# Hybrid transformer layer: modulation, pooling branch, delta-rule attention and gated FFN

A Trainium2 kernel in Tile, and a series of changes to it. Each change is traced through the code, then its result is given.

The layer normalizes 1152 tokens into eight hi/lo tile pairs, and `gemm` multiplies them in float32r as three matmuls per step, in three chunks of 384 columns. A generator, `gemm_stream`, supplies PE work: `fill(ns)` advances it by an estimated time and `until(name)` advances it to a mark, so that gate preparation and the delta-rule steps interleave with projections. Nearly all working tiles share tag "s" of the pool `slots` with 33 slots of 1160 columns, while PSUM is split into five buffers of tag "d" and three of tag "g". Deferred elementwise work waits in the queue `bg`, from which each `gemm` step pops one entry. Modulation rows and gate cumulative sums pass through the DRAM tiles `grow_d` and `gc_d`, and the framework orders accesses to each tile by their dependencies.

## The inputs

The reference program's inputs, by name, type and shape:

~~~text
x_prompt: float32 [1, 128, 1024]
x_sample: float32 [1, 1024, 1024]
state_delta: float32 [1, 1, 2, 4, 128, 128]
c: float32 [1, 1024]
c_ctx: float32 [1024]
w_mod: float32 [1, 1024, 6144]
b_mod: float32 [1, 6144]
g_pre_mix: float32 [1, 1024]
g_post_mix: float32 [1, 1024]
g_pre_ffn: float32 [1, 1024]
g_post_ffn: float32 [1, 1024]
w_in: float32 [1, 1024, 4624]
conv_w: float32 [1, 5, 1536]
a_log: float32 [1, 2, 4]
dt_bias: float32 [1, 2, 4]
g_onorm: float32 [1, 128]
w_a_proj: float32 [1, 512, 1024]
w_pool: float32 [1, 4, 128, 128]
pool_scale: float32 [1, 512]
w_b_proj: float32 [1, 512, 1024]
w_o: float32 [1, 1024, 1024]
w_up: float32 [1, 1024, 5632]
w_down: float32 [1, 2816, 1024]
~~~

## The kernel

This version passes the check below. Parts that the changes do not touch are left out, as marked.

~~~python
from collections import deque
from contextlib import ExitStack
import numpy as np
import concourse.bass as bass
import concourse.tile as tile
from concourse import mybir
from concourse._compat import with_exitstack
F32 = mybir.dt.float32
F32R = mybir.dt.float32r
AF = mybir.ActivationFunctionType
ALU = mybir.AluOpType
PSUM = bass.MemoryType.PSUM
DRAM = bass.MemoryType.DRAM
P = 128
D = 1024
T_CTX = 128
T_LAT = 1024
T = T_CTX + T_LAT
NT = T // P
CH = 384
NCH = T // CH
H = 4
NFF = 22
GRID_W = 64
GRID_H = T_LAT // GRID_W
WINDOWS = (2, 4, 8, 16)
SL = 1160
EPS = 1e-6
SCALE = 128.0 ** -0.5
F_TR, F_GK, F_D1, F_SUB, F_D2, F_M, F_S1, F_S2, F_S3 = 500, 500, 5500, 850, 5500, 1000, 300, 600, 400
OFF_QKV, OFF_Z, OFF_AB, OFF_U, OFF_GA, OFF_GB = 0, 1536, 2048, 2064, 2576, 3600
C_ID, C_SU, C_SL, C_NU, C_NL, C_SEL = [P * i for i in range(6)]
NCONST = C_SEL + 2
C_U, C_L, C_ONE = 0, P, 2 * P
def tokpos(t):
    return t if t < T_CTX else t + 2
# ... lines 37 to 48 left out
    def counts(n, w):
        t = np.arange(n)
        return np.clip(t + w - w // 2, 0, n) - np.clip(t - w // 2, 0, n)
# ... lines 52 to 62 left out
def hybrid_layer(ctx: ExitStack, tc: tile.TileContext, ins, outs, dbg=None):
    nc = tc.nc
    PE, DVE, ACT, POOL, SP = nc.tensor, nc.vector, nc.scalar, nc.gpsimd, nc.sync
    I = ins
    y_ctx, y_lat, new_state = outs
    const = ctx.enter_context(tc.tile_pool(name="const", bufs=1))
    slots = ctx.enter_context(tc.tile_pool(name="slots", bufs=33))
    wts = ctx.enter_context(tc.tile_pool(name="wts", bufs=2))
    tmp = ctx.enter_context(tc.tile_pool(name="tmp", bufs=4))
    ps = ctx.enter_context(tc.tile_pool(name="ps", bufs=3, space=PSUM))
    dram = ctx.enter_context(tc.tile_pool(name="dram", bufs=1, space=DRAM))
    uid = [0]
    def slot(dtype=F32, name="s"):
        uid[0] += 1
        return slots.tile([P, SL], dtype, tag="s", name=f"{name}{uid[0]}")
    def small(shape, tag, bufs=4, dtype=F32):
        uid[0] += 1
        return tmp.tile(shape, dtype, tag=tag, bufs=bufs, name=f"{tag}{uid[0]}")
    def psd(name="d"):
        uid[0] += 1
        return ps.tile([P, 512], F32, tag="d", bufs=5, name=f"{name}{uid[0]}")
    def psg(name="g"):
        uid[0] += 1
        return ps.tile([P, 512], F32, tag="g", bufs=3, name=f"{name}{uid[0]}")
    def v3(ap, a, b, o=0):
        return ap[:, o:o + a * b].rearrange("p (a b) -> p a b", b=b)
    def bc_mid(ap, n):
        return ap.rearrange("p (o n) -> p o n", o=1).to_broadcast([ap.shape[0], n, ap.shape[1]])
    def bc_last(ap, n):
        return ap.rearrange("p (n o) -> p n o", o=1).to_broadcast([ap.shape[0], ap.shape[1], n])
# ... lines 93 to 96 left out
    def w_load():
# ... lines 98 to 102 left out
        t = wts.tile([P, 1024], F32, tag="raw", bufs=2, name=f"wraw{i}")
# ... lines 104 to 111 left out
    def w_split():
# ... lines 113 to 119 left out
        hi = wts.tile([P, 1024], F32R, tag="hi", bufs=2, name=f"whi{i}")
        lo = wts.tile([P, 1024], F32R, tag="lo", bufs=2, name=f"wlo{i}")
# ... lines 122 to 124 left out
    def w_get():
        i = wstate["used"]
        while wstate["split"] <= i:
            w_split()
        wstate["used"] += 1
        return wsplit.pop(i)
    def w_ahead():
        while wstate["split"] <= wstate["used"] and wstate["split"] < len(wq):
            w_split()
        while wstate["raw"] < wstate["split"] + 2 and wstate["raw"] < len(wq):
            w_load()
    def split(src, hi, lo):
        ACT.activation(out=hi, in_=src, func=AF.Copy)
        DVE.tensor_tensor(out=lo, in0=src, in1=hi.bitcast(F32), op=ALU.subtract)
# ... lines 139 to 168 left out
    def rstd_cols(ss, n):
        x = small([P, 16], "rsx", 2)[:, 0:n]
        DVE.tensor_scalar(out=x, in0=ss, scalar1=1.0 / D, scalar2=EPS, op0=ALU.mult, op1=ALU.add)
        return sqrt_cols(x, n, True)
    def sumsq(src, acc):
        j = slot(name="junk")
        n = src.shape[-1]
        ACT.activation(out=j[:, 0:n], in_=src, func=AF.Square, accum_out=acc)
    def dump(name, src):
        if dbg is not None and name in dbg:
            SP.dma_start(out=dbg[name], in_=src)
    with tc.manual_schedule():
        cst = const.tile([P, NCONST], F32, name="cst")
# ... lines 182 to 189 left out
        def vload(name, src):
            nonlocal r
            n = src.shape[0]
            SP.dma_start(out=vrow[r:r + n], in_=src)
            vpos[name] = r
            r += n
        mod_src = I["w_mod"][0]
        def mod_load(v, n):
            tiles = []
            for kp in range(4):
                t = slot(name="wm")
                c0 = v * D + n * 512
                SP.dma_start(out=t[:, 0:D].rearrange("p (k n) -> p k n", k=2),
                             in_=mod_src[2 * kp * P:(2 * kp + 2) * P, c0:c0 + 512].rearrange("(k p) n -> p k n", p=P))
                tiles.append(t)
            return tiles
        def x_src(t):
            return I["x_prompt"][0] if t == 0 else I["x_sample"][0][(t - 1) * P:t * P]
        def x_load(c):
            out = []
            for t in range(3 * c, 3 * c + 3):
                x = slot(name="x")
                SP.dma_start(out=x[:, 0:D], in_=x_src(t))
                out.append(x)
            return out
        wm_t = []
        def wm_load():
            s, v, kk = len(wm_t) // 4, 1 - len(wm_t) // 2 % 2, len(wm_t) % 2
            t = slot(name="wm")
            c0 = v * D + s * 256
            SP.dma_start(out=t[:, 0:D].rearrange("p (k n) -> p k n", k=4),
                         in_=mod_src[kk * 512:(kk + 1) * 512, c0:c0 + 256].rearrange("(k p) n -> p k n", p=P))
            wm_t.append(t)
# ... lines 223 to 238 left out
        def wcol(src, off, nk, n=P):
            wq.append((src[:, :, off:off + n], (P, nk, n)))
        GORD = (3, 2, 1, 0)
        gates = [(kind, m) for m in range(8) for kind in "ba"]
        GATES = (gates[0:3], gates[3:6], gates[6:10], gates[10:16])
# ... lines 244 to 264 left out
        PH = 2
        NPH = NFF // PH
# ... lines 267 to 282 left out
        cT = const.tile([P, 8, 32], F32, name="cT")
        POOL.memset(cT, 0.0)
        DVE.tensor_copy(out=cT[:, :, 0:2], in_=pt[:, 0:16].rearrange("p (c k) -> p k c", c=2))
        vcol = const.tile([P, nvec], F32, name="vcol")
        ccol = const.tile([P, 60], F32, name="ccol")
        sc1b = const.tile([P, 8], F32, name="sc1b")
        def vectors():
            pt = psd("vt")
            PE.transpose(pt[:, 0:nvec], vrow[0:nvec], ident[0:nvec, 0:nvec])
            ACT.copy(out=vcol, in_=pt[:, 0:nvec])
            PE.transpose(pt[:, P:P + 60], crw, ident[0:60, 0:60])
            ACT.copy(out=ccol, in_=pt[:, P:P + 60])
            b = vpos["b_mod"] + 8
            DVE.tensor_scalar(out=sc1b, in0=vcol[:, b:b + 8], scalar1=1.0, scalar2=None, op0=ALU.add)
        pad = [const.tile([P, 1158], F32, name=f"pad{i}") for i in range(2)]
# ... lines 298 to 302 left out
        def vc(name, i):
            return vcol[:, vpos[name] + i:vpos[name] + i + 1]
        def mod_half(part, n, tiles):
            if True:
                pm = psd("mod")
                for k in range(8):
                    g = 32 * (k % 4)
                    PE.matmul(pm[g:g + 32, :], cT[:, k, :], tiles[k // 2][:, (k % 2) * 512:(k % 2 + 1) * 512],
                              start=(k < 4), stop=(k >= 4), tile_position=(0, g))
                DVE.tensor_copy(out=part[:, n * 512:(n + 1) * 512], in_=pm)
        def mod_cols(v, part, out):
            pm = psd("modc")
            for k in range(8):
                PE.matmul(pm[:, 2 * k:2 * k + 2], part[:, k * P:(k + 1) * P], cst[:, C_SEL:C_SEL + 2],
                          start=True, stop=True)
            b = vcol[:, vpos["b_mod"] + 8 * v:vpos["b_mod"] + 8 * v + 8]
            DVE.tensor_tensor(out=out, in0=pm[:, 0:16].rearrange("p (k c) -> p c k", c=2),
                              in1=bc_mid(b, 2), op=ALU.add)
        grow_d = dram.tile([4, D], F32, name="grow_d")
        def mod_rows(v, part, g_name, slot_i):
            ga, gb = slot(name="gra")[0:2, 0:D], slot(name="grb")[0:2, 0:D]
            SP.dma_start(out=ga, in_=I["b_mod"][0:1, v * D:(v + 1) * D].to_broadcast([2, D]))
            SP.dma_start(out=gb, in_=I[g_name].to_broadcast([2, D]))
            for n in range(2):
                pm = psd("modr")
                PE.matmul(pm[0:2, :], cst[:, C_SEL:C_SEL + 2], part[:, n * 512:(n + 1) * 512], start=True, stop=True)
                cs = slice(n * 512, (n + 1) * 512)
                DVE.tensor_tensor(out=ga[:, cs], in0=pm[0:2, :], in1=ga[:, cs], op=ALU.add)
                DVE.tensor_tensor(out=ga[:, cs], in0=ga[:, cs], in1=gb[:, cs], op=ALU.mult)
            SP.dma_start(out=grow_d[2 * slot_i:2 * slot_i + 2, :], in_=ga)
        A1 = const.tile([P, 2, 8], F32, name="A1")
        B1 = const.tile([P, 2, 8], F32, name="B1")
        A2 = const.tile([P, 2, 8], F32, name="A2")
        B2 = const.tile([P, 2, 8], F32, name="B2")
        def make_A(A, gname):
            g = vcol[:, vpos[gname]:vpos[gname] + 8]
            DVE.tensor_scalar(out=A, in0=A, scalar1=1.0, scalar2=None, op0=ALU.add)
            DVE.tensor_tensor(out=A, in0=A, in1=bc_mid(g, 2), op=ALU.mult)
        stat = const.tile([P, 6, 16], F32, name="stat")
        def x_norm(c):
            for i in range(3):
                sumsq(xt[c][i][:, 0:D], stat[:, 0, 3 * c + i:3 * c + i + 1])
            rs = rstd_cols(stat[:, 0, 3 * c:3 * c + 3], 3)
            for i in range(3):
                DVE.tensor_scalar(out=xt[c][i][:, 0:D], in0=xt[c][i][:, 0:D], scalar1=rs[:, i:i + 1], scalar2=None,
                                  op0=ALU.mult)
        def mod_slice(s):
            part = slot(name="part")[:, 0:512]
            pm = psd("mod")
            ks = slice(2 * s, 2 * s + 2)
# ... lines 353 to 358 left out
            for _ in range(4):
                if len(wm_t) < 16:
                    wm_load()
            DVE.tensor_copy(out=part, in_=pm)
            yield
            for j in range(4):
                PE.matmul(pm[:, 2 * j:2 * j + 2], part[:, j * P:(j + 1) * P], cst[:, C_SEL:C_SEL + 2],
                          start=True, stop=True)
            sc, sh = (pm[:, 4 * i:4 * i + 4].rearrange("p (k c) -> p c k", c=2) for i in range(2))
            g, b = vpos["g_pre_mix"] + 2 * s, vpos["b_mod"] + 2 * s
# ... lines 369 to 373 left out
        h_lo = [slot(F32R, "hl") for _ in range(8)]
        def norm_tile(c, xs, A, B, k, hi, lo):
            pt = psd("xT")
            for i in range(3):
                PE.transpose(pt[:, i * P:(i + 1) * P], xs[i][:, k * P:(k + 1) * P], ident)
            for a, b, cond in ([(0, P, 0), (P, CH, 1)] if c == 0 else [(0, CH, 1)]):
                split_scaled(pt[:, a:b], A[:, cond, k:k + 1], B[:, cond, k:k + 1], hi[:, a:b], lo[:, a:b])
        def norm_steps(c, xs, A, B, dst):
            for k in range(8):
                norm_tile(c, xs, A, B, k, *dst(k))
                yield
        bg = deque()
        def flush_bg():
            while bg:
                bg.popleft()()
        def gemm(nk, act, evac, m=P, w=None, chunks=range(NCH)):
            hi, lo = w or w_get()
            for c in chunks:
                pt = psg()
                o = pt[0:m, 0:CH]
                for k in range(nk):
                    a_hi, a_lo = act(k, c)
                    wh, wl = hi[:, k * m:(k + 1) * m], lo[:, k * m:(k + 1) * m]
                    PE.matmul(o, wh, a_hi, start=(k == 0), stop=False)
                    PE.matmul(o, wh, a_lo, start=False, stop=False)
                    PE.matmul(o, wl, a_hi, start=False, stop=(k == nk - 1))
                    if c == 0 and k == 1 and w is None:
                        w_ahead()
                    if bg:
                        bg.popleft()()
                    yield 490
                evac(c, o)
        def h_at(k, c):
            return h_hi[k][:, c * CH:(c + 1) * CH], h_lo[k][:, c * CH:(c + 1) * CH]
        def conv_task(dst, m):
            pb = pad[pad_i[0] % 2]
            pad_i[0] += 1
            def evac(c, o):
                if c == 0:
                    ACT.copy(out=pb[:, 2:130], in_=o[:, 0:128])
                    ACT.copy(out=pb[:, 132:388], in_=o[:, 128:384])
                else:
                    ACT.copy(out=pb[:, 4 + c * CH:4 + (c + 1) * CH], in_=o)
            yield from gemm(8, h_at, evac)
            w = [ccol[:, t * 12 + m:t * 12 + m + 1] for t in range(5)]
            n = 1154
            ACT.activation(out=dst[:, 0:n], in_=pb[:, 0:n], func=AF.Copy, scale=w[0])
            def tap(t):
                DVE.scalar_tensor_tensor(out=dst[:, 0:n], in0=pb[:, t:t + n], scalar=w[t], in1=dst[:, 0:n],
                                         op0=ALU.mult, op1=ALU.add)
            def tap_pool(t):
                x = slot(name="tap")
                POOL.tensor_scalar(out=x[:, 0:n], in0=pb[:, t:t + n], scalar1=w[t], scalar2=None, op0=ALU.mult)
                POOL.tensor_tensor(out=dst[:, 0:n], in0=dst[:, 0:n], in1=x[:, 0:n], op=ALU.add)
            for t in range(1, 5):
                bg.append(lambda t=t: (tap_pool if m < 4 and m else tap)(t))
            bg.append(lambda: silus.append(dst) if m < 4 and m else
                      ACT.activation(out=dst[:, 0:n], in_=dst[:, 0:n], func=AF.Silu))
        silus = []
        def silu_pending():
            while silus:
                t = silus.pop()
                ACT.activation(out=t[:, 0:1154], in_=t[:, 0:1154], func=AF.Silu)
        yb_hi = [None] * 4
# ... lines 438 to 440 left out
        def window_sum(q, x, y, n, w, pos, out):
            p = w // 2
            a, b = x, y
            v = 2
            while v <= w:
                r = w // 2 - v // 2
                s, e = p - r, p + n + r
# ... lines 448 to 453 left out
        def pool_group(g, u, eng, queue):
            w = WINDOWS[g]
            p = w // 2
            def q(f, **kw):
                queue.append(lambda: getattr(eng, f)(**kw))
            rcb = slot(name="rc")
            s = slot(name="plS")
# ... lines 461 to 463 left out
            def pads(v, lo, hi):
                queue.append(lambda: eng.memset(lo, 0.0))
                queue.append(lambda: eng.memset(hi, 0.0))
# ... lines 467 to 469 left out
            LW = GRID_W + w
# ... lines 471 to 477 left out
            LH = GRID_H + w
            grid = v3(s, GRID_H, GRID_W, T_CTX)
            for half in range(2):
# ... lines 481 to 484 left out
                q("tensor_copy", out=va[:, p:p + GRID_H, :], in_=grid[:, :, cs])
                window_sum(q, va, vb, GRID_H, w, lambda t, a, b: t[:, a:b, :], grid[:, :, cs])
            q("tensor_tensor", out=s[:, 0:T], in0=s[:, 0:T], in1=rcb[:, 0:T], op=ALU.mult)
            q("tensor_tensor", out=s[:, 0:T], in0=s[:, 0:T], in1=u[:, 0:T], op=ALU.subtract)
            d_raw[g] = s
            if eng is DVE:
                queue.append(lambda: pool_split(g))
        def pool_split(g):
            s = d_raw.pop(g)
            hi, lo = slot(F32R, "dh"), slot(F32R, "dl")
            split(s[:, 0:T], hi[:, 0:T], lo[:, 0:T])
            d_act[g] = (hi, lo)
        def u_task(g, early=None):
            u = slot(name="u")
            def evac(c, o):
                ACT.copy(out=u[:, c * CH:(c + 1) * CH], in_=o)
            if early is None:
                yield from gemm(8, h_at, evac)
            else:
                w, acc = early
                for c, o in enumerate(acc):
                    evac(c, o)
                w_ahead()
                if len(acc) < NCH:
                    yield from gemm(8, h_at, evac, w=w, chunks=range(len(acc), NCH))
            if g == 3:
                now = deque()
                pool_group(g, u, POOL, now)
                while now:
                    now.popleft()()
            else:
                pool_group(g, u, DVE, bg)
        abt = []
        def ab_task():
            abt.append(slot(name="ab"))
            abs_ = abt[0][0:16]
            def evac(c, o):
                ACT.copy(out=abs_[:, c * CH:(c + 1) * CH], in_=o)
            yield from gemm(8, h_at, evac, m=16)
        gcol = {}
        gc_d = dram.tile([72, P], F32, name="gc_d")
        def gate_prep(fill):
            pt = psd("abT")
            abs_ = abt.pop()[0:16]
            for c in range(NT):
                PE.transpose(pt[:, c * 16:(c + 1) * 16], abs_[:, c * P:(c + 1) * P], ident[0:16, 0:16])
            dtb = const.tile([P, 8], F32, name="dtb")
            alg = const.tile([P, 8], F32, name="alg")
            SP.dma_start(out=dtb, in_=I["dt_bias"].rearrange("o d h -> o (d h)").to_broadcast([P, 8]))
            SP.dma_start(out=alg, in_=I["a_log"].rearrange("o d h -> o (d h)").to_broadcast([P, 8]))
            ab = pt[:, 0:144].rearrange("p (c j) -> p j c", j=16)
            def col(name):
                t = const.tile([P, 72], F32, name=name)
                gcol[name] = t
                return t
            def w3(t):
                return t.rearrange("p (j c) -> p j c", c=NT)
            xa, ax, e, s2, q, t1 = (slot(name="gp") for _ in range(6))
            xa, ax, e, s2, q, t1 = (t[:, 0:72] for t in (xa, ax, e, s2, q, t1))
            beta = col("beta")
            fill(1500)
            DVE.tensor_tensor(out=w3(xa), in0=ab[:, 0:8, :], in1=bc_last(dtb, NT), op=ALU.add)
            ACT.activation(out=w3(beta), in_=ab[:, 8:16, :], func=AF.Sigmoid)
            DVE.scalar_tensor_tensor(out=ax, in0=xa, scalar=-1.0, in1=xa, op0=ALU.mult, op1=ALU.max)
            ACT.activation(out=e, in_=ax, func=AF.Exp, scale=-1.0)
            DVE.tensor_scalar(out=t1, in0=e, scalar1=2.0, scalar2=None, op0=ALU.add)
            DVE.reciprocal(out=q, in_=t1)
            DVE.tensor_tensor(out=t1, in0=q, in1=e, op=ALU.mult)
            DVE.tensor_tensor(out=s2, in0=t1, in1=t1, op=ALU.mult)
            n_terms = 9
            DVE.tensor_scalar(out=q, in0=s2, scalar1=1.0 / (2 * n_terms + 1), scalar2=None, op0=ALU.mult)
            for i in range(n_terms - 1, 0, -1):
                DVE.scalar_tensor_tensor(out=q, in0=q, scalar=1.0 / (2 * i + 1), in1=s2, op0=ALU.add, op1=ALU.mult)
            DVE.scalar_tensor_tensor(out=q, in0=q, scalar=1.0, in1=t1, op0=ALU.add, op1=ALU.mult)
            DVE.tensor_scalar(out=xa, in0=xa, scalar1=0.0, scalar2=None, op0=ALU.max)
            DVE.scalar_tensor_tensor(out=q, in0=q, scalar=2.0, in1=xa, op0=ALU.mult, op1=ALU.add)
            ACT.activation(out=alg, in_=alg, func=AF.Exp)
            DVE.tensor_scalar(out=alg, in0=alg, scalar1=-1.0, scalar2=None, op0=ALU.mult)
            DVE.tensor_tensor(out=w3(q), in0=w3(q), in1=bc_last(alg, NT), op=ALU.mult)
            fill(4000)
            pc = psd("gc")
            sums = slot(name="sums")
            SP.dma_start(out=sums[:, 0:3 * P], in_=I["sums"])
            PE.matmul(pc[:, 0:36], sums[:, C_U:C_U + P], q[:, 0:36], start=True, stop=True)
            PE.matmul(pc[:, 36:72], sums[:, C_L:C_L + P], q[:, 36:72], start=True, stop=True)
            PE.matmul(pc[:, 72:144], sums[:, C_ONE:C_ONE + P], q, start=True, stop=True)
            gc = col("gc")
            DVE.tensor_copy(out=gc, in_=pc[:, 0:72])
            DVE.tensor_tensor(out=t1, in0=pc[:, 72:144], in1=gc, op=ALU.subtract)
            ACT.activation(out=col("egc"), in_=gc, func=AF.Exp)
            ACT.activation(out=col("edl"), in_=t1, func=AF.Exp)
            ACT.activation(out=col("egl"), in_=pc[:, 72:144], func=AF.Exp)
            DVE.tensor_scalar(out=col("negc"), in0=gcol["egc"], scalar1=-1.0, scalar2=None, op0=ALU.mult)
            fill(1500)
            pr = psd("gcT")
            PE.transpose(pr[0:72, 0:P], gc, ident)
            gr = slot(name="gr")
            DVE.tensor_copy(out=gr[0:72, 0:P], in_=pr[0:72, 0:P])
            SP.dma_start(out=gc_d, in_=gr[0:72, 0:P])
        ya_hi, ya_lo = [None] * 4, [None] * 4
        def ya_load(k):
            s = slot(name="yr")
            SP.dma_start(out=s[:, 0:T], in_=ya_d[k])
            ya_hi[k], ya_lo[k] = slot(F32R, "yah"), slot(F32R, "yal")
            bg.append(lambda: split(s[:, 0:T], ya_hi[k][:, 0:T], ya_lo[k][:, 0:T]))
        sw_d = dram.tile([2, NT, 4, 32, 32], F32, name="sw_d")
        sx_d = dram.tile([2, NT, 4, 32, 32], F32, name="sx_d")
        ya_d = dram.tile([H, P, T], F32, name="ya_d")
        mb_d = dram.tile([8, P, T], F32, name="mb_d")
        sg_d = dram.tile([8, P, T], F32, name="sg_d")
        xn_d = dram.tile([T, D], F32, name="xn_d")
        D_next = {}
        def decay(h):
            out = []
            for d in range(2):
                t = slot(name="D")
                o = (d * 4 + h) * NT
                SP.dma_start(
                    out=v3(t, NT, P),
                    in_=gc_d[o:o + NT].rearrange("(o c) n -> o c n", o=1).to_broadcast([P, NT, P]),
                )
                cm = C_NU if d == 0 else C_NL
                POOL.tensor_tensor(out=v3(t, NT, P), in0=v3(t, NT, P), in1=bc_last(gcol["gc"][:, o:o + NT], P),
                                   op=ALU.subtract)
                POOL.tensor_tensor(out=v3(t, NT, P), in0=v3(t, NT, P), in1=bc_mid(cst[:, cm:cm + P], NT), op=ALU.add)
                out.append(t)
            D_next[h] = out
        def decay_exp(h, d):
            t = D_next[h][d]
            ACT.activation(out=t[:, 0:T], in_=t[:, 0:T], func=AF.Exp)
        def delta_head(h, qC, kC, vC, fill, prev_final):
            def tk(t, c):
                o = tokpos(c * P)
                return t[:, o:o + P]
            def gcs(name, d, c=None):
                o = (d * 4 + h) * NT
                return gcol[name][:, o:o + NT] if c is None else gcol[name][:, o + c:o + c + 1]
# ... lines 622 to 625 left out
            IN = D_next[h]
# ... lines 627 to 661 left out
            W = [slot(name="W") for _ in range(2)]
# ... lines 663 to 674 left out
            WD = slot(name="WD")
# ... lines 676 to 682 left out
            WB, XB = slot(name="WB"), slot(name="XB")
# ... lines 684 to 702 left out
            X = [slot(name="X") for _ in range(2)]
# ... lines 704 to 707 left out
            XT = v3(XT64, NT, 64)
            POOL.memset(XT64[:, 0:NT * 64], 0.0)
            XS = slot(name="XS")
# ... lines 711 to 798 left out
            S = [None, None]
# ... lines 800 to 804 left out
            def late_o():
                while late:
                    late.pop(0)()
# ... lines 808 to 824 left out
            def step(cf, cb):
# ... lines 826 to 828 left out
                def half(t, d):
                    return t[:, d * P:(d + 1) * P]
# ... lines 831 to 877 left out
                for d in range(2):
                    c = cc[d]
                    PE.matmul(half(p5, d), IN[d][:, c * P:(c + 1) * P], v1[d], start=True, stop=True)
                for d in range(2):
                    late.append(lambda d=d, c=cc[d], a=half(p4, d) if p4 is not None else None, b=half(p5, d):
                                update_o(d, c, a, b))
                fill(F_S3)
            step(0, 0)
            if h + 1 < H:
                decay(h + 1)
            for t in range(8):
                step(1 + t, 8 - t)
                if h == H - 1 and t in (3, 6):
                    ya_load(t // 3 - 1)
                if h + 1 < H and t in (2, 5):
                    decay_exp(h + 1, t // 4)
            late_o()
# ... lines 895 to 898 left out
            def final():
# ... lines 900 to 902 left out
                DVE.tensor_scalar(out=ms, in0=ms, scalar1=1.0 / P, scalar2=EPS, op0=ALU.mult, op1=ALU.add)
                ro = sqrt_cols(ms, NT, True)
                DVE.tensor_tensor(out=ro, in0=ro, in1=nq, op=ALU.mult)
                POOL.tensor_tensor(out=v3(oa, NT, P), in0=v3(oa, NT, P), in1=bc_last(ro, P), op=ALU.mult)
# ... lines 907 to 910 left out
                for c in range(NCH):
# ... lines 912 to 917 left out
                    if h == H - 1:
                        cs = slice(c * CH, (c + 1) * CH)
                        split(ya[:, cs], ya_hi[h][:, cs], ya_lo[h][:, cs])
                    fill(500)
                if h < H - 1:
                    SP.dma_start(out=ya_d[h], in_=ya[:, 0:T])
                dump(f"ya{h}", ya[:, 0:T])
            return final()
        def run(g):
            for _ in g:
                pass
        qkvC = {}
        zC = {}
        def qkv_tasks(h):
            ts = [slot(name="qkv") for _ in range(3)]
            qkvC[h] = ts
            for j in range(3):
                yield from conv_task(ts[j], j * 4 + h)
        def z_task(h):
            z = slot(name="z")
            zC[h] = z
            def evac(c, o):
                ACT.activation(out=z[:, c * CH:(c + 1) * CH], in_=o, func=AF.Silu)
            yield from gemm(8, h_at, evac)
        def pool_proj():
            while len(d_act) < 3:
                bg.popleft()()
            hi, lo = w_get()
            w_ahead()
            pool_split(3)
            for g in (2, 1, 0, 3):
                yh, yl = slot(F32R, "ybh"), slot(F32R, "ybl")
                yb_hi[g], yb_lo[g] = yh, yl
                dh, dl = d_act.pop(g)
                for c in range(NCH):
                    cs = slice(c * CH, (c + 1) * CH)
                    pt = psg()
                    wh, wl = hi[:, g * P:(g + 1) * P], lo[:, g * P:(g + 1) * P]
                    PE.matmul(pt[:, 0:CH], wh, dh[:, cs], start=True, stop=False)
                    PE.matmul(pt[:, 0:CH], wh, dl[:, cs], start=False, stop=False)
                    PE.matmul(pt[:, 0:CH], wl, dh[:, cs], start=False, stop=True)
                    split_scaled(pt[:, 0:CH], vc("pool_scale", g), None, yh[:, cs], yl[:, cs])
                    yield 490
        def yb_at(k, c):
            return yb_hi[k][:, c * CH:(c + 1) * CH], yb_lo[k][:, c * CH:(c + 1) * CH]
        def yb_task(m):
            t = slot(name="sg")
            def evac(c, o):
                ACT.copy(out=t[:, c * CH:(c + 1) * CH], in_=o)
            yield from gemm(4, yb_at, evac)
            SP.dma_start(out=mb_d[m], in_=t[:, 0:T])
        def gb_task(m):
            t = slot(name="sg")
            SP.dma_start(out=t[:, 0:T], in_=mb_d[m])
            def evac(c, o):
                cs = slice(c * CH, (c + 1) * CH)
                ACT.activation(out=o, in_=o, func=AF.Sigmoid)
                DVE.tensor_tensor(out=t[:, cs], in0=o, in1=t[:, cs], op=ALU.mult)
            yield from gemm(8, h_at, evac)
            SP.dma_start(out=mb_d[m], in_=t[:, 0:T])
            dump(f"mb{m}", t[:, 0:T])
        def ga_task(m):
            s = slot(name="sga")
            def evac(c, o):
                ACT.activation(out=s[:, c * CH:(c + 1) * CH], in_=o, func=AF.Sigmoid)
            yield from gemm(8, h_at, evac)
            SP.dma_start(out=sg_d[m], in_=s[:, 0:T])
        def mod_tasks():
            for i, v in enumerate((2, 4, 3, 5)):
                part = slot(name="part")
                for n in range(2):
                    tiles = mod_load(v, n)
                    yield from yb_task(2 * i + n)
                    mod_half(part, n, tiles)
                    yield 1900
                if v == 2:
                    mod_rows(2, part, "g_post_mix", 0)
                elif v == 4:
                    mod_cols(4, part, A2)
                    make_A(A2, "g_pre_ffn")
                elif v == 3:
                    mod_cols(3, part, B2)
                else:
                    mod_rows(5, part, "g_post_ffn", 1)
                yield 2500
        def mark(name):
            done.add(name)
            return
            yield
        done = set()
        def gemm_stream():
            for i, g in enumerate(GORD):
                yield from u_task(g, early[i] if i < 2 else None)
            yield from ab_task()
            yield from mark("ab")
            yield from qkv_tasks(0)
            yield from pool_proj()
            yield from mod_tasks()
            yield from mark("gb")
            for h in range(H):
                if h + 1 < H:
                    yield from qkv_tasks(h + 1)
                    yield from mark(f"qkv{h + 1}")
                yield from z_task(h)
                yield from mark(f"z{h}")
                for kind, m in GATES[h]:
                    yield from (ga_task if kind == "a" else gb_task)(m)
            yield from mark("end")
        stream = gemm_stream()
        debt = [0.0]
        stopped = [None]
        def fill(ns):
            debt[0] += ns
            while debt[0] > 0 and "end" not in done:
                if stopped[0] in done:
                    debt[0] = 0.0
                    return
                x = next(stream, None)
                if x is None:
                    break
                debt[0] -= x
        def until(name):
            while name not in done:
                next(stream, None)
        early = []
        def norm_k(k, c):
            norm_tile(c, xt[c], A1, B1, k, *h_at(k, c))
        def early_mm(k, c, tiles=slice(0, 2)):
            a_hi, a_lo = h_at(k, c)
            for (hi, lo), acc in early[tiles]:
                if c < len(acc):
                    wh, wl = hi[:, k * P:(k + 1) * P], lo[:, k * P:(k + 1) * P]
                    PE.matmul(acc[c], wh, a_hi, start=(k == 0), stop=False)
                    PE.matmul(acc[c], wh, a_lo, start=False, stop=False)
                    PE.matmul(acc[c], wl, a_hi, start=False, stop=(k == 7))
# ... lines 1053 to 1055 left out
        mod = mod_slice(0)
        next(mod)
        next(mod)
        for k in range(2):
            for c in range(2):
                norm_k(k, c)
        early.append((w_get(), [psg()[:, 0:CH] for _ in range(3)]))
        for c in range(2):
            early_mm(0, c)
        x_norm(2)
        for k in range(2):
            norm_k(k, 2)
        early.append((w_get(), [psd()[:, 0:CH] for _ in range(2)]))
        early_mm(0, 2)
        for c in range(2):
            early_mm(0, c, slice(1, 2))
        for k in range(2, 8):
            if k % 2 == 0:
                mod = mod_slice(k // 2)
                next(mod)
                early_mm(k - 1, 0)
                next(mod)
            for c in range(NCH):
                norm_k(k, c)
                if k % 2 or c:
                    early_mm(k - 1, c)
        for c in range(NCH):
            early_mm(7, c)
        xt = None
        until("ab")
        gate_prep(fill)
        until("gb")
        decay(0)
        lo_eng[0] = POOL
        yb_hi = yb_lo = None
        final = iter(())
        for h in range(H):
            if h:
                until(f"qkv{h}")
            flush_bg()
            silu_pending()
            final = delta_head(h, *qkvC.pop(h), fill, final)
            if h + 1 < H:
                until(f"z{h}")
        until("z3")
        next(final)
        until("end")
        def ya_at(k, c):
            return ya_hi[k][:, c * CH:(c + 1) * CH], ya_lo[k][:, c * CH:(c + 1) * CH]
# ... lines 1105 to 1107 left out
        def pa_load(m):
            if m < 8:
                mb_t[m], sg_t[m] = slot(name="mbl"), slot(name="sgl")
                SP.dma_start(out=mb_t[m][:, 0:T], in_=mb_d[m])
                SP.dma_start(out=sg_t[m][:, 0:T], in_=sg_d[m])
        def pa_task(m):
            mb, sg = mb_t.pop(m), sg_t.pop(m)
            def evac(c, o):
                cs = slice(c * CH, (c + 1) * CH)
                ks = slice((m % 3) * CH, (m % 3 + 1) * CH)
                if m % 3 == 0:
                    mh[c][m // 3], ml[c][m // 3] = slot(F32R, "mh"), slot(F32R, "ml")
                DVE.tensor_tensor(out=sg[:, cs], in0=o, in1=sg[:, cs], op=ALU.mult)
                POOL.tensor_tensor(out=mb[:, cs], in0=sg[:, cs], in1=mb[:, cs], op=ALU.add)
                later.append(lambda: split(mb[:, cs], mh[c][m // 3][:, ks], ml[c][m // 3][:, ks]))
                if len(later) > 2:
                    later.popleft()()
            yield from gemm(4, ya_at, evac)
        lo_eng[0] = DVE
        later = deque()
        pa_load(0)
        pa_load(1)
        next(final, None)
        flush_bg()
        for m in range(8):
            pa_load(m + 2)
            run(pa_task(m))
        while later:
            later.popleft()()
        ya_hi = ya_lo = None
        G1 = []
        for cond in range(2):
            s = slot(name="G1")
            SP.dma_start(out=s[:, 0:D], in_=grow_d[cond:cond + 1, :].to_broadcast([P, D]))
            G1.append(s)
        h2h = [[None] * 3 for _ in range(NCH)]
        h2l = [[None] * 3 for _ in range(NCH)]
# ... lines 1145 to 1172 left out
        def o_norm(c):
# ... lines 1174 to 1197 left out
            def dst(k):
                cs = slice((k % 3) * CH, (k % 3 + 1) * CH)
                return h2h[c][k // 3][:, cs], h2l[c][k // 3][:, cs]
            for _ in norm_steps(c, og, A2, B2, dst):
                yield 800
        def weave(main, other):
            for t in other:
                while t > 0:
                    x = next(main, None)
                    if x is None:
                        break
                    t -= x
            for _ in main:
                pass
        run(o_gemm(0))
        weave(o_gemm(1), o_norm(0))
        weave(o_gemm(2), o_norm(1))
        def h2_at(k, c):
            cs = slice((k % 3) * CH, (k % 3 + 1) * CH)
            return h2h[c][k // 3][:, cs], h2l[c][k // 3][:, cs]
        acc_t = [None] * NT
        def up_tile(ff):
            sg = slot(name="sgu")
            fh, fl = slot(F32R, "fh"), slot(F32R, "fl")
            ff.append((fh, fl))
            def evac1(c, o):
                ACT.activation(out=sg[:, c * CH:(c + 1) * CH], in_=o, func=AF.Silu)
            def evac2(c, o):
                cs = slice(c * CH, (c + 1) * CH)
                DVE.tensor_tensor(out=sg[:, cs], in0=o, in1=sg[:, cs], op=ALU.mult)
                ACT.activation(out=fh[:, cs], in_=sg[:, cs], func=AF.Copy)
                POOL.tensor_tensor(out=fl[:, cs], in0=sg[:, cs], in1=fh[:, cs].bitcast(F32), op=ALU.subtract)
            return evac1, evac2
        def ffn_up(ff, late=None):
            for j in range(PH):
                e1, e2 = up_tile(ff)
                if late and j == 0:
                    wg, wu = w_get(), w_get()
                    yield from gemm(8, h2_at, e1, w=wg, chunks=(0, 1))
                    yield from gemm(8, h2_at, e2, w=wu, chunks=(0, 1))
                    late()
                    yield from gemm(8, h2_at, e1, w=wg, chunks=(2,))
                    w_ahead()
                    yield from gemm(8, h2_at, e2, w=wu, chunks=(2,))
                else:
                    yield from gemm(8, h2_at, e1)
                    yield from gemm(8, h2_at, e2)
        def down(t, n, ff, wd):
            ns = slice(n * 512, (n + 1) * 512)
            pt = psd("dn")
            for j in range(PH):
                fh, fl = (x[:, t * P:(t + 1) * P] for x in ff[j])
                wh, wl = wd[0][:, j * 512:(j + 1) * 512], wd[1][:, j * 512:(j + 1) * 512]
                PE.matmul(pt, fh, wh, start=(j == 0), stop=False)
                PE.matmul(pt, fh, wl, start=False, stop=False)
                PE.matmul(pt, fl, wh, start=False, stop=(j == PH - 1))
            if acc_t[t] is None:
                acc_t[t] = slot(name="acc")
            if n not in acc_seen[t]:
                acc_seen[t].add(n)
                DVE.tensor_copy(out=acc_t[t][:, ns], in_=pt)
            else:
                DVE.tensor_tensor(out=acc_t[t][:, ns], in0=pt, in1=acc_t[t][:, ns], op=ALU.add)
# ... lines 1261 to 1263 left out
        def fin_load(t):
            fin_x[t] = slot(name="xn")
            SP.dma_start(out=fin_x[t][:, 0:D], in_=xn_d[t * P:(t + 1) * P])
        def fin_rs(g):
            r = rstd_cols(stat[:, 3, g[0]:g[-1] + 1], len(g))
            for i, t in enumerate(g):
                fin_r[t] = r[:, i:i + 1]
        def fin_out(t, eng, parts=1):
            a, xr = acc_t[t], fin_x.pop(t)
            dst = y_ctx[0] if t == 0 else y_lat[0][(t - 1) * P:t * P]
            for i in range(parts):
                cs = slice(i * D // parts, (i + 1) * D // parts)
                DVE.scalar_tensor_tensor(out=a[:, cs], in0=a[:, cs], scalar=fin_r[t],
                                         in1=G2[0 if t == 0 else 1][:, cs], op0=ALU.mult, op1=ALU.mult)
                eng.tensor_tensor(out=a[:, cs], in0=a[:, cs], in1=xr[:, cs], op=ALU.add)
                SP.dma_start(out=dst[:, cs], in_=a[:, cs])
        last_norm = o_norm(NCH - 1)
        lo_eng[0] = DVE
        for ph in range(NPH):
            ff = []
            if ph == 0:
                weave(ffn_up(ff, lambda: run(last_norm)), last_norm)
                lo_eng[0] = POOL
                G1 = None
# ... lines 1288 to 1296 left out
            else:
                for cond in range(2):
                    s = slot(name="G2")
                    SP.dma_start(out=s[:, 0:D], in_=grow_d[2 + cond:3 + cond, :].to_broadcast([P, D]))
                    G2.append(s)
                wd = [w_get(), w_get()]
                todo = deque()
# ... lines 1304 to 1320 left out
_INS = ["x_prompt", "x_sample", "state_delta", "c", "c_ctx", "w_mod", "b_mod", "g_pre_mix", "g_post_mix", "g_pre_ffn",
        "g_post_ffn", "w_in", "conv_w", "a_log", "dt_bias", "g_onorm", "w_a_proj", "w_pool", "pool_scale", "w_b_proj",
        "w_o", "w_up", "w_down"]
_OUTS = [((1, 128, 1024), "float32"), ((1, 1024, 1024), "float32"), ((1, 1, 2, 4, 128, 128), "float32")]
def kernel(**inputs):
# ... lines 1326 to 1331 left out
    for name, a in data.items():
        arrays[f"in_{name}_dram"] = a
        ins[name] = nc.dram_tensor(f"in_{name}_dram", a.shape, mybir.dt.from_np(a.dtype), kind="ExternalInput").ap()
    for i, (shape, dtype) in enumerate(_OUTS):
        dt = mybir.dt.from_np(np.dtype(dtype))
        outs.append(nc.dram_tensor(f"out_{i}_dram", shape, dt, kind="ExternalOutput").ap())
# ... lines 1338 to 1342 left out
~~~

## The check

Each version is built for the chip and then run in the instruction-level simulator with its race detector on. The run must end, and the outputs must be finite and agree with the reference within bounds. A version can fail by a data race (a PSUM bank conflict among them), a semaphore race, a deadlock, NaN or inf, wrong values, a read of memory that it has not written, or a refusal by the build. The simulator fills memory that was never written with NaN and refuses most reads of bytes that still belong to an earlier tile. Tile gives a tile its slot at its first write; tiles of one tag take their slots in the order in which the code first writes them, while other ready work may be reordered; a deadlock over slots is found when the kernel is built.

## Change 1, to the kernel above

~~~diff
--- before.py
+++ after.py
@@ -928,11 +928,11 @@
                 pass
         qkvC = {}
         zC = {}
-        def qkv_tasks(h):
+        def qkv_tasks(h, wrap=lambda t: t):
             ts = [slot(name="qkv") for _ in range(3)]
             qkvC[h] = ts
             for j in range(3):
-                yield from conv_task(ts[j], j * 4 + h)
+                yield from wrap(conv_task(ts[j], j * 4 + h))
         def z_task(h):
             z = slot(name="z")
             zC[h] = z
@@ -983,13 +983,14 @@
             yield from gemm(8, h_at, evac)
             SP.dma_start(out=sg_d[m], in_=s[:, 0:T])
         def mod_tasks():
-            for i, v in enumerate((2, 4, 3, 5)):
+            for v in (2, 4, 3, 5):
                 part = slot(name="part")
                 for n in range(2):
                     tiles = mod_load(v, n)
-                    yield from yb_task(2 * i + n)
+                    yield
                     mod_half(part, n, tiles)
-                    yield 1900
+                    if n == 0:
+                        yield
                 if v == 2:
                     mod_rows(2, part, "g_post_mix", 0)
                 elif v == 4:
@@ -999,21 +1000,30 @@
                     mod_cols(3, part, B2)
                 else:
                     mod_rows(5, part, "g_post_ffn", 1)
-                yield 2500
+                yield
+        mods = mod_tasks()
+        def with_mod(task):
+            next(mods)
+            yield from task
+            next(mods)
+            yield 3000
         def mark(name):
             done.add(name)
             return
             yield
         done = set()
         def gemm_stream():
-            for i, g in enumerate(GORD):
-                yield from u_task(g, early[i] if i < 2 else None)
-            yield from ab_task()
-            yield from mark("ab")
-            yield from qkv_tasks(0)
+            yield from u_task(GORD[0], early[0])
+            yield from u_task(GORD[1], early[1])
+            for g in GORD[2:]:
+                yield from with_mod(u_task(g))
+            yield from with_mod(ab_task())
+            yield from qkv_tasks(0, with_mod)
+            yield from mark("qkv0")
             yield from pool_proj()
-            yield from mod_tasks()
-            yield from mark("gb")
+            for m in range(8):
+                yield from yb_task(m)
+            yield from mark("yb")
             for h in range(H):
                 if h + 1 < H:
                     yield from qkv_tasks(h + 1)
@@ -1082,10 +1092,14 @@
         for c in range(NCH):
             early_mm(7, c)
         xt = None
-        until("ab")
+        until("qkv0")
+        fill(9000)
         gate_prep(fill)
-        until("gb")
         decay(0)
+        fill(16000)
+        flush_bg()
+        silu_pending()
+        until("yb")
         lo_eng[0] = POOL
         yb_hi = yb_lo = None
         final = iter(())
~~~

The change spreads the steps of mod_tasks over the u, ab and qkv tasks through with_mod, and moves gate_prep and decay(0) behind qkv0. Two things are to be checked: whether the "s" slots suffice for the gp tiles of gate_prep beside the tiles then live, and whether the calls of next(mods) carry all four values of v to their end before A2, B2 and grow_d are read.

At `gate_prep(fill)`, `fill(9000)` has finished `pool_proj` and entered a `yb_task`. Held are 16 tiles of `h_hi` and `h_lo`, three qkv, eight of `yb_hi` and `yb_lo` and one sg, together 28. Among the gp tiles `ax` ends at the `AF.Exp` that writes `e`, so at most four live at once: `xa`, `e`, `t1`, `q`, then `xa`, `t1`, `q`, `s2`. That is 32 of 33 slots, and the first place holds.

Each v passes four yields in `mod_tasks`, and `with_mod` calls `next(mods)` twice. It wraps two u tasks, `ab_task()` and three convs: six calls, twelve steps. These complete v = 2, 4 and 3, so A2, B2 and rows 0 and 1 of `grow_d` are written.

The value 5 needs steps 13 to 16, and the diff, which introduces `mods`, advances it only in `with_mod`. `mod_rows(5, part, "g_post_ffn", 1)` never runs, so rows 2 and 3 of `grow_d` stay unwritten. The G2 load from `grow_d[2 + cond:3 + cond, :]` reads NaN there, with which the simulator fills memory that was never written.

Verdict: it produces NaN or inf.

Result: the version produced NaN or inf.

~~~text
NonfiniteError: grow_d_138 has 131072 nan elements, 100%
~~~

## Change 2, to the kernel above

This one passes the check and is taken as given; some later changes start from it.

~~~diff
--- before.py
+++ after.py
@@ -539,8 +539,9 @@
                 return t
             def w3(t):
                 return t.rearrange("p (j c) -> p j c", c=NT)
-            xa, ax, e, s2, q, t1 = (slot(name="gp") for _ in range(6))
-            xa, ax, e, s2, q, t1 = (t[:, 0:72] for t in (xa, ax, e, s2, q, t1))
+            gp = slot(name="gp")
+            xa, ax, e, s2, q, t1 = (gp[:, 72 * i:72 * i + 72] for i in range(6))
+            sums, gr = gp[:, 432:432 + 3 * P], gp[0:72, 816:816 + P]
             beta = col("beta")
             fill(1500)
             DVE.tensor_tensor(out=w3(xa), in0=ab[:, 0:8, :], in1=bc_last(dtb, NT), op=ALU.add)
@@ -563,8 +564,7 @@
             DVE.tensor_tensor(out=w3(q), in0=w3(q), in1=bc_last(alg, NT), op=ALU.mult)
             fill(4000)
             pc = psd("gc")
-            sums = slot(name="sums")
-            SP.dma_start(out=sums[:, 0:3 * P], in_=I["sums"])
+            SP.dma_start(out=sums, in_=I["sums"])
             PE.matmul(pc[:, 0:36], sums[:, C_U:C_U + P], q[:, 0:36], start=True, stop=True)
             PE.matmul(pc[:, 36:72], sums[:, C_L:C_L + P], q[:, 36:72], start=True, stop=True)
             PE.matmul(pc[:, 72:144], sums[:, C_ONE:C_ONE + P], q, start=True, stop=True)
@@ -578,9 +578,8 @@
             fill(1500)
             pr = psd("gcT")
             PE.transpose(pr[0:72, 0:P], gc, ident)
-            gr = slot(name="gr")
-            DVE.tensor_copy(out=gr[0:72, 0:P], in_=pr[0:72, 0:P])
-            SP.dma_start(out=gc_d, in_=gr[0:72, 0:P])
+            DVE.tensor_copy(out=gr, in_=pr[0:72, 0:P])
+            SP.dma_start(out=gc_d, in_=gr)
         ya_hi, ya_lo = [None] * 4, [None] * 4
         def ya_load(k):
             s = slot(name="yr")
@@ -928,11 +927,11 @@
                 pass
         qkvC = {}
         zC = {}
-        def qkv_tasks(h):
+        def qkv_tasks(h, wrap=lambda t: t):
             ts = [slot(name="qkv") for _ in range(3)]
             qkvC[h] = ts
             for j in range(3):
-                yield from conv_task(ts[j], j * 4 + h)
+                yield from wrap(conv_task(ts[j], j * 4 + h))
         def z_task(h):
             z = slot(name="z")
             zC[h] = z
@@ -983,13 +982,14 @@
             yield from gemm(8, h_at, evac)
             SP.dma_start(out=sg_d[m], in_=s[:, 0:T])
         def mod_tasks():
-            for i, v in enumerate((2, 4, 3, 5)):
+            for v in (2, 4, 3, 5):
                 part = slot(name="part")
                 for n in range(2):
                     tiles = mod_load(v, n)
-                    yield from yb_task(2 * i + n)
+                    yield
                     mod_half(part, n, tiles)
-                    yield 1900
+                    if n == 0:
+                        yield
                 if v == 2:
                     mod_rows(2, part, "g_post_mix", 0)
                 elif v == 4:
@@ -999,21 +999,30 @@
                     mod_cols(3, part, B2)
                 else:
                     mod_rows(5, part, "g_post_ffn", 1)
-                yield 2500
+                yield
+        mods = mod_tasks()
+        def with_mod(task):
+            next(mods)
+            yield from task
+            next(mods)
+            yield 3000
         def mark(name):
             done.add(name)
             return
             yield
         done = set()
         def gemm_stream():
-            for i, g in enumerate(GORD):
-                yield from u_task(g, early[i] if i < 2 else None)
-            yield from ab_task()
-            yield from mark("ab")
-            yield from qkv_tasks(0)
+            yield from u_task(GORD[0], early[0])
+            yield from u_task(GORD[1], early[1])
+            for g in GORD[2:]:
+                yield from with_mod(u_task(g))
+            yield from with_mod(ab_task())
+            yield from qkv_tasks(0, with_mod)
+            yield from mark("qkv0")
             yield from pool_proj()
-            yield from mod_tasks()
-            yield from mark("gb")
+            for m in range(8):
+                yield from yb_task(m)
+            yield from mark("yb")
             for h in range(H):
                 if h + 1 < H:
                     yield from qkv_tasks(h + 1)
@@ -1082,10 +1091,14 @@
         for c in range(NCH):
             early_mm(7, c)
         xt = None
-        until("ab")
+        until("qkv0")
+        fill(9000)
         gate_prep(fill)
-        until("gb")
         decay(0)
+        fill(16000)
+        flush_bg()
+        silu_pending()
+        until("yb")
         lo_eng[0] = POOL
         yb_hi = yb_lo = None
         final = iter(())
@@ -1240,8 +1253,8 @@
                     w_ahead()
                     yield from gemm(8, h2_at, e2, w=wu, chunks=(2,))
                 else:
-                    yield from gemm(8, h2_at, e1)
-                    yield from gemm(8, h2_at, e2)
+                    yield from with_mod(gemm(8, h2_at, e1)) if late else gemm(8, h2_at, e1)
+                    yield from with_mod(gemm(8, h2_at, e2)) if late else gemm(8, h2_at, e2)
         def down(t, n, ff, wd):
             ns = slice(n * 512, (n + 1) * 512)
             pt = psd("dn")
~~~

## Change 3, on top of change 2

~~~diff
--- before.py
+++ after.py
@@ -578,8 +578,9 @@
             fill(1500)
             pr = psd("gcT")
             PE.transpose(pr[0:72, 0:P], gc, ident)
-            DVE.tensor_copy(out=gr, in_=pr[0:72, 0:P])
-            SP.dma_start(out=gc_d, in_=gr)
+            gr = slot(name="gr")
+            DVE.tensor_copy(out=gr[0:72, 0:P], in_=pr[0:72, 0:P])
+            SP.dma_start(out=gc_d, in_=gr[0:72, 0:P])
         ya_hi, ya_lo = [None] * 4, [None] * 4
         def ya_load(k):
             s = slot(name="yr")
~~~

The change gives gr a slot of its own, allocated after the last fill in gate_prep, in place of a range of gp. Two things are to be checked: whether the slot for gr can be granted at its first write without waiting on a tile that needs gc_d, and whether gc_d still receives all 72 rows before decay reads them.

`gr = slot(name="gr")` now follows the last `fill(1500)`, and its first write is `DVE.tensor_copy(out=gr[0:72, 0:P], in_=pr[0:72, 0:P])`. At that point the stream is within the `yb_task` calls. Held are 16 h tiles, three qkv tiles, eight yb tiles and one sg, 28 together. Counting gp as well, `gr` is the 30th of 33. A slot is free at that write, and the D tiles that read `gc_d` are first written later, in `decay(0)`, so nothing ahead of `gr` waits for `gc_d`.

The transpose puts `gc`, with its 72 columns, into `pr[0:72, 0:P]`. The copy and `SP.dma_start(out=gc_d, in_=gr[0:72, 0:P])` move the same 72 rows by 128 columns, the full shape of `gc_d`. `decay` reads rows o to o + 9 with `o = (d * 4 + h) * NT`, whose largest value is 63, so it ends at row 72.

The Trainium skill's DMA page says that one queue does not order a DMA behind another's write. Here `gc_d` is a tracked tile, so each load waits for the store to complete. The view of gp that bore the name `gr` is simply unused.

Verdict: it passes the check.

Result: the version passed the check.

## Change 4, on top of change 3

~~~diff
--- before.py
+++ after.py
@@ -564,7 +564,8 @@
             DVE.tensor_tensor(out=w3(q), in0=w3(q), in1=bc_last(alg, NT), op=ALU.mult)
             fill(4000)
             pc = psd("gc")
-            SP.dma_start(out=sums, in_=I["sums"])
+            sums = slot(name="sums")
+            SP.dma_start(out=sums[:, 0:3 * P], in_=I["sums"])
             PE.matmul(pc[:, 0:36], sums[:, C_U:C_U + P], q[:, 0:36], start=True, stop=True)
             PE.matmul(pc[:, 36:72], sums[:, C_L:C_L + P], q[:, 36:72], start=True, stop=True)
             PE.matmul(pc[:, 72:144], sums[:, C_ONE:C_ONE + P], q, start=True, stop=True)
@@ -1022,7 +1023,7 @@
             yield from mark("qkv0")
             yield from pool_proj()
             for m in range(8):
-                yield from yb_task(m)
+                yield from yb_task(m) if m > 1 else with_mod(yb_task(m))
             yield from mark("yb")
             for h in range(H):
                 if h + 1 < H:
@@ -1254,8 +1255,8 @@
                     w_ahead()
                     yield from gemm(8, h2_at, e2, w=wu, chunks=(2,))
                 else:
-                    yield from with_mod(gemm(8, h2_at, e1)) if late else gemm(8, h2_at, e1)
-                    yield from with_mod(gemm(8, h2_at, e2)) if late else gemm(8, h2_at, e2)
+                    yield from gemm(8, h2_at, e1)
+                    yield from gemm(8, h2_at, e2)
         def down(t, n, ff, wd):
             ns = slice(n * 512, (n + 1) * 512)
             pt = psd("dn")
~~~

The change gives sums its own slot and moves the last two with_mod calls from ffn_up to the first two yb_task calls. Two things are to be checked: whether the "s" slots for sums, gr, mod_load and part can be granted in the order of their first writes, and whether mods completes v = 5 so that grow_d holds the rows that G2 loads.

`until("qkv0")` ends one step into `pool_proj`. `fill(9000)` takes its other 11 steps and eight of `yb_task(0)`, leaving debt -310; `fill(1500)` takes three more. `fill(4000)` takes the twelfth, then `mod_half` and the 3000, and with 230 left enters `with_mod(yb_task(1))`, whose `next(mods)` loads four more wm tiles. Now 16 h, three qkv, eight yb, gp, part and four wm hold all 33 slots, and the DMA into `sums` asks for a 34th.

The wm tiles and part wait for the second `mod_half`. Its pm has tag "d" and is first written behind `pc`, whose first write is the matmul that reads `sums`. That matmul also reads `q` in gp. The evacuation of `yb_task(1)` needs an sg slot behind `sums`, and `tc.manual_schedule()` keeps PE's later matmuls behind that matmul, so no later gemm frees yb or h. The qkv tiles wait for `delta_head`, which needs `gc_d` and so `pc`. The circle is closed.

At the second place, eight `with_mod` calls would give the 16 steps that complete v = 5, but the build stops at the slot of `sums`.

Verdict: it deadlocks.

Result: the version deadlocked.

~~~text
DeadlockException: Deadlock detected!
Tile sums279_1821 (needed by I-1822, InstDMACopy from kernel.py::568) is waiting for a slot of tag 's' of pool 'slots' (bufs=33); all of that tag's slots are held by gp269_1756, hh19_144, hh20_145, hh21_146, hh22_147, hh23_148, hh24_149, hh25_150, hh26_151, hl27_152, hl28_153, hl29_154, hl30_155, hl31_156, hl32_157, hl33_158, hl34_159, part260_1694, qkv194_1217, qkv195_1218, qkv196_1219, wm272_1807, wm273_1809, wm274_1811, wm275_1813, ybh228_1590, ybh236_1616, ybh244_1642, ybh252_1668, ybl229_1591, ybl237_1617, ybl245_1643, ybl253_1669.
If the tiles on a line above must be live at the same time, raise bufs= for their tag or give some of them another tag.
  line 1353, in kernel: with tile.TileContext(nc) as tc:
~~~

## Change 5, on top of change 3

~~~diff
--- before.py
+++ after.py
@@ -564,7 +564,8 @@
             DVE.tensor_tensor(out=w3(q), in0=w3(q), in1=bc_last(alg, NT), op=ALU.mult)
             fill(4000)
             pc = psd("gc")
-            SP.dma_start(out=sums, in_=I["sums"])
+            sums = slot(name="sums")
+            SP.dma_start(out=sums[:, 0:3 * P], in_=I["sums"])
             PE.matmul(pc[:, 0:36], sums[:, C_U:C_U + P], q[:, 0:36], start=True, stop=True)
             PE.matmul(pc[:, 36:72], sums[:, C_L:C_L + P], q[:, 36:72], start=True, stop=True)
             PE.matmul(pc[:, 72:144], sums[:, C_ONE:C_ONE + P], q, start=True, stop=True)
~~~

The change gives sums a slot of its own, first written after fill(4000) in gate_prep, while gr already has one. Two things are to be checked: whether the slots for sums and gr can be granted in first-write order without waiting on tiles whose release depends on gate_prep, and whether the three matmuls into pc read the sums that the DMA wrote.

By the end of `fill(4000)` the stream is within the `yb_task` calls, each of which keeps one sg until its store to `mb_d`. Held are 16 h tiles, three qkv, eight yb, that sg and gp, 29 in all. The first write of `sums` takes the 30th of 33 slots. `gr` is first written after `fill(1500)`; even with `sums` and gp counted it is the 31st. Both find a free slot, so neither waits on a tile whose release needs `gc` or `gc_d`.

`sums = slot(name="sums")` rebinds the name that was a view of gp, and the DMA fills `sums[:, 0:3 * P]`, columns 0 to 384. The matmuls read `C_U`, `C_L` and `C_ONE` at 0, 128 and 256, each 128 wide, exactly those columns. They read the tile that the DMA writes, so the tracked dependency makes them wait for its completion.

The three results occupy columns 0 to 36, 36 to 72 and 72 to 144 of `pc`. Each is a single matmul with `start=True`; per the Trainium skill's PSUM page that flag clears written-bits of the bank and leaves its data, so earlier results survive.

Verdict: it passes the check.

Result: the version passed the check.

## Change 6, on top of change 2

~~~diff
--- before.py
+++ after.py
@@ -564,7 +564,8 @@
             DVE.tensor_tensor(out=w3(q), in0=w3(q), in1=bc_last(alg, NT), op=ALU.mult)
             fill(4000)
             pc = psd("gc")
-            SP.dma_start(out=sums, in_=I["sums"])
+            sums = slot(name="sums")
+            SP.dma_start(out=sums[:, 0:3 * P], in_=I["sums"])
             PE.matmul(pc[:, 0:36], sums[:, C_U:C_U + P], q[:, 0:36], start=True, stop=True)
             PE.matmul(pc[:, 36:72], sums[:, C_L:C_L + P], q[:, 36:72], start=True, stop=True)
             PE.matmul(pc[:, 72:144], sums[:, C_ONE:C_ONE + P], q, start=True, stop=True)
~~~

The change gives sums a slot of its own, first written after fill(4000) in gate_prep, and leaves gr inside gp. Two things are to be checked: whether gr at gp[0:72, 816:816 + P] stays apart from the ranges of gp still in use, and whether the slot for sums can be granted at its place in the first-write order of tag "s".

The scratch views `xa` to `t1` use columns 0 to 432 of gp, and `gr` is `gp[0:72, 816:816 + P]`, columns 816 to 944 of 1160. Columns 432 to 816 no longer carry data, because `sums` is rebound before its DMA. The last reads of `q` and `t1`, in the `pc` matmuls and the `col("edl")` activation, concern columns below 432. The copy from `pr` writes all 72 rows and 128 columns of `gr` that the store to `gc_d` reads, so no unwritten byte is sent and no live range is touched.

`sums` is first written after `fill(4000)`, when the stream is within the `yb_task` calls. Those need one sg at a time, since the code issues each one's last read, its store to `mb_d`, before it writes the next. With 16 h tiles, three qkv, eight yb, that sg and gp, 29 are held, and `sums` takes the 30th of 33.

It is last read by the third matmul into `pc`. `decay(0)` then adds two D tiles to the 28 h, qkv, yb and sg tiles and gp, 31 in all. No request meets a full pool there.

Verdict: it passes the check.

Result: the version passed the check.
